# A change to a kernel

A Trainium2 kernel in raw Bass. Each change is traced through the code before it is run; then its result is given, and at the end why.

## The inputs

From the reference program:

~~~python
D_MODEL = 1024
BATCH = 1
SEQ = 1024
DEPTH = 2
DEC_BATCH = 8
DEC_SEQ = 1
PAST_LEN = 1024
PAGE_SIZE = 128
N_POOL_LAYERS = DEPTH // 2
N_ATTN_LAYERS = DEPTH - N_POOL_LAYERS
POOL_WINDOWS = (2, 4, 8, 16)
POOL_GROUP_W = D_MODEL // len(POOL_WINDOWS)
POOL_HIST = max(POOL_WINDOWS) - 1
D_FF = 2816
CONV_W = 3
ATTN_GROUPS = ((128, 1), (512, 4), (2048, 16))
N_GROUPS = len(ATTN_GROUPS)
HEADS_PER_GROUP = 8
HEAD_DIM = 64
ROT_DIM = HEAD_DIM // 4
ROPE_THETA = 500000.0
ATTN_BLOCK = 128
NORM_EPS = 1e-6
NEG_INF = -1e30
kernel_name = "yoco_pool_dilated_decoder_step"
_drawn_inputs = setup_inputs
def setup_inputs(seed: int = 0) -> dict:
    key = jax.random.key(seed)
    ks = jax.random.split(key, 22)
    f32 = jnp.float32
    def nrm(k, shape, s):
        return jax.random.normal(k, shape, f32) * s
    qkv_w = N_GROUPS * HEADS_PER_GROUP * HEAD_DIM
    out_w = HEADS_PER_GROUP * HEAD_DIM
    kv_shape = lambda win: (DEC_BATCH, min(win, PAST_LEN), 2, HEADS_PER_GROUP, HEAD_DIM)
    return {
        'x_prompt': nrm(ks[0], (BATCH, SEQ, D_MODEL), 1.0),
        'x_sample': nrm(ks[1], (DEC_BATCH, DEC_SEQ, D_MODEL), 1.0),
        'state_pool': nrm(ks[2], (N_POOL_LAYERS, DEC_BATCH, POOL_HIST, D_MODEL), 1.0),
        'state_conv': nrm(ks[3], (DEPTH, DEC_BATCH, CONV_W - 1, 2 * D_FF), 1.0),
        'cache_kv_w128': nrm(ks[4], kv_shape(ATTN_GROUPS[0][0]), 1.0),
        'cache_kv_w512': nrm(ks[5], kv_shape(ATTN_GROUPS[1][0]), 1.0),
        'cache_kv_w2048': nrm(ks[6], kv_shape(ATTN_GROUPS[2][0]), 1.0),
        'g_pool': 1.0 + nrm(ks[7], (N_POOL_LAYERS, D_MODEL), 0.05),
        'w_pool': nrm(ks[8], (N_POOL_LAYERS, len(POOL_WINDOWS), POOL_GROUP_W, POOL_GROUP_W), POOL_GROUP_W ** -0.5),
        'pool_scale': 1.0 + nrm(ks[9], (N_POOL_LAYERS, D_MODEL), 0.05),
        'g_ffn': 1.0 + nrm(ks[10], (DEPTH, D_MODEL), 0.05),
        'w_up': nrm(ks[11], (DEPTH, D_MODEL, 2 * D_FF), D_MODEL ** -0.5),
        'conv_w': nrm(ks[12], (DEPTH, CONV_W, 2 * D_FF), CONV_W ** -0.5),
        'conv_b': nrm(ks[13], (DEPTH, 2 * D_FF), 0.01),
        'w_down': nrm(ks[14], (DEPTH, D_FF, D_MODEL), D_FF ** -0.5),
        'g_kv': 1.0 + nrm(ks[15], (D_MODEL,), 0.05),
        'w_kv': nrm(ks[16], (D_MODEL, 2 * qkv_w), D_MODEL ** -0.5),
        'k_gain': 1.0 + nrm(ks[17], (HEAD_DIM,), 0.05),
        'g_attn': 1.0 + nrm(ks[18], (N_ATTN_LAYERS, D_MODEL), 0.05),
        'w_q': nrm(ks[19], (N_ATTN_LAYERS, D_MODEL, qkv_w), D_MODEL ** -0.5),
        'q_gain': 1.0 + nrm(ks[20], (N_ATTN_LAYERS, HEAD_DIM), 0.05),
        'w_o': nrm(ks[21], (N_ATTN_LAYERS, out_w, D_MODEL), out_w ** -0.5),
    }
def setup_inputs(seed=0):
    import zlib
    import numpy as np
    out = dict(_drawn_inputs(seed))
    spreads = {}
    factors = {'conv_b': 6.611, 'g_attn': 8.0, 'q_gain': 8.0}
    for name, (base, spread) in spreads.items():
        noise = np.random.default_rng([zlib.crc32(name.encode()), seed]).standard_normal(out[name].shape)
        drawn = base * np.exp(spread * noise) if base else spread * noise
        out[name] = jnp.asarray(drawn.astype(out[name].dtype))
    for name, factor in factors.items():
        out[name] = (out[name] * factor).astype(out[name].dtype)
    return out
~~~

## The kernel

This version passes the check below. Parts that the changes do not touch are left out, as marked.

~~~python
from contextlib import ExitStack
import numpy as np
import concourse.bass as bass
import concourse.mybir as mybir
P = 128
D = 1024
T = 1024
NS = 8
N = T + NS
NC = 3
NW = N // NC
HN = N // 2
HB = HN // 2
KH = D // P // 2
KC = D // P
# ... lines 16 to 26 left out
HEADS = 8
# ... lines 28 to 43 left out
def build(nc, a, o):
    with ExitStack() as ctx:
# ... lines 46 to 65 left out
        sq = sb("sq", [P, 2, 16 + N])
# ... lines 67 to 78 left out
        rtmp = sb("rtmp", [P, 4, 9])
# ... lines 80 to 111 left out
        phist = sb("phist", [NS * HIST, D], F32, r1)
# ... lines 113 to 134 left out
        yst = sb("yst", [P, 9, D], F32, r1)
# ... lines 136 to 172 left out
        xin = sb("xin", [P, 8, D], F32, r2)
        band = sb("band", [P, 2, 4, BW], F32, r2)
        xsin = sb("xsin", [NS, D], F32, r2)
# ... lines 176 to 196 left out
        sb("over_wo", [P, 8 * N + 8 * D], F32, r2)
# ... lines 198 to 212 left out
        woh = sb("woh", [P, 4, D], F32R, r2)
        wol = sb("wol", [P, 4, D], F32R, r2)
        r2.close()
        sq_flat = sq[:, :, :].rearrange("p s n -> p (s n)")
# ... lines 217 to 224 left out
        srow = sq[0:NS, 1, 512:512 + QW]
# ... lines 226 to 240 left out
        tsum = nc.dram_tensor("tsum", [DEPTH, 4, NF // 2, P, HN], F32, kind="Internal").ap()
# ... lines 242 to 245 left out
        in_id, in_ph, in_xs, in_v, in_ch = (sem(n) for n in ("in_id", "in_ph", "in_xs", "in_v", "in_ch"))
# ... lines 247 to 249 left out
        pro_v = sem("pro_v")
        pro_a = sem("pro_a")
        vec = sem("vec")
        ssq = sem("ssq")
# ... lines 254 to 267 left out
        class Split:
            def __init__(self, sq, acc):
                self.sq = sq
# ... lines 271 to 357 left out
        def wait(e, s, v):
            if not isinstance(v, int) or v > 0:
                e.wait_ge(s, v)
# ... lines 361 to 383 left out
        def high_done(L, b, k):
            return (xb_h, 7 * KH * L + SPLITS[L].index((b, k)) + 1)
        LOWS = [list(order) for order in SPLITS]
        LOWS[1].remove(("T2", 2))
        LOWS[1].insert(LOWS[1].index(("T1", 3)) + 1, ("T2", 2))
        def low_done(L, b, k):
            return (xb_l, 7 * KH * L + LOWS[L].index((b, k)) + 1)
        def sum_done(L, t, k):
            return (xb_t, 4 * KH * L + SUMS[L].index((t, k)) + 1)
        def spilled(L, d):
            return (x_dma[d % 4], 16 + 32 * L + 16 * (d // 4 + 1))
        def half(t, h):
            return t[..., h * HN:(h + 1) * HN]
        def xgain(L, d):
            return gT[:, G_FFN + KC * L + d:G_FFN + KC * L + d + 1]
        def sp_spill(sp, L, done, some):
            for i in some:
                d = XORDER[L][i]
                sp.wait_ge(done, i + 1 + (EARLY if L else 0))
                if d >= 4:
                    sp.wait_ge(*spilled(L, d - 4))
                sp.dma_start(xsp[d], x[:, d, :]).then_inc(x_dma[d % 4], 16)
        def square_at(i):
            return acc[:, :] if i % 3 == 2 else sq[:, i % 3, 0:N]
        def act_square(act, L, i, d):
            S = split[2 * L]
            if i >= 3:
                act.wait_ge(split_acc, S.acc + i - 2)
            to = square_at(i) if L == 0 else acc[:, :] if i == 0 else sq[:, i % 2, 0:N]
            nc.scalar.activation(to, x[:, d, :], ACT.Square).then_inc(split_sq, 1)
        def pe_squares(pe, d):
            pe.wait_ge(split_sq, split[0].sq + d + 1)
            pe_square_sums(pe, square_at(d), d == 0).then_inc(*((split_acc, 1) if d < KC - 1 else (f_sums, 1)))
        def pe_square_sums(pe, src, first):
            for i in range(9):
                mm = pe.matmul(ps[0:MT[i], 7, 256 + i:257 + i], src[:, i * P:i * P + MT[i]], ones[:, 0:1],
                               start=(first and i == 0), stop=True, skip_group_check=True)
            return mm
        def act_high(act, L, b, k):
            src, scale = {"B11": (half(x[:, k, :], 0), xgain(L, k)), "T1": (half(x[:, k, :], 0), xgain(L, k)),
                          "T2": (half(x[:, k, :], 0), -1.0), "B21": (half(x[:, KH + k, :], 0), xgain(L, KH + k)),
                          "B22": (half(x[:, KH + k, :], 1), 1.0), "T3": (half(x[:, k, :], 1), -1.0),
                          "T4": (half(x[:, KH + k, :], 0), -1.0)}[b]
            if b[0] == "T":
                act.wait_ge(*sum_done(L, int(b[1]), k))
            if b == "B22":
                act.wait_ge(xb_m, KH * L + k + 1)
            nc.scalar.activation(blocks[b][0][:, k, :], src, ACT.Copy, scale=scale).then_inc(xb_h, 1)
        def act_scaled(act, L, k):
            act.wait_ge(*spilled(L, KH + k))
            act.wait_ge(split_sq, split[2 * L].sq + XORDER[L].index(KH + k) + 1)
            r = half(x[:, KH + k, :], 1)
            nc.scalar.activation(r, r, ACT.Copy, scale=xgain(L, KH + k)).then_inc(xb_m, 1)
        def dve_low(v, L, b, k):
            src, scale = {"B11": (half(x[:, k, :], 0), xgain(L, k)), "T1": (half(x[:, k, :], 0), xgain(L, k)),
                          "T2": (half(x[:, k, :], 0), -1.0), "B21": (half(x[:, KH + k, :], 0), xgain(L, KH + k)),
                          "B22": (half(x[:, KH + k, :], 1), 1.0), "T3": (half(x[:, k, :], 1), -1.0),
                          "T4": (half(x[:, KH + k, :], 0), -1.0)}[b]
            hi, lo = (t[:, k, :] for t in blocks[b])
            v.wait_ge(*high_done(L, b, k))
            nc.vector.scalar_tensor_tensor(out=lo, in0=src, scalar=scale, in1=hi.bitcast(F32), op0=ALU.mult,
                                           op1=ALU.subtract).then_inc(xb_l, 1)
        def dve_sum(v, L, t, k):
            l0, r0 = half(x[:, k, :], 0), half(x[:, k, :], 1)
            l1, r1_ = half(x[:, KH + k, :], 0), half(x[:, KH + k, :], 1)
            if t == 1:
                v.wait_ge(*spilled(L, k))
                ins = nc.vector.tensor_tensor(l0, l0, r0, ALU.subtract)
            elif t == 2:
                v.wait_ge(xb_m, KH * L + k + 1)
                ins = nc.vector.scalar_tensor_tensor(out=l0, in0=l0, scalar=xgain(L, k), in1=r1_, op0=ALU.mult, op1=ALU.add)
            elif t == 3:
                v.wait_ge(xb_m, KH * L + k + 1)
                ins = nc.vector.scalar_tensor_tensor(out=r0, in0=r0, scalar=xgain(L, k), in1=r1_, op0=ALU.mult,
                                                     op1=ALU.subtract)
            else:
                v.wait_ge(*high_done(L, "T2", k))
                ins = nc.vector.scalar_tensor_tensor(out=l1, in0=l1, scalar=xgain(L, KH + k), in1=l0, op0=ALU.mult,
                                                     op1=ALU.subtract)
            ins.then_inc(xb_t, 1)
        def pool_split(g, S):
            for d in range(1, KC - 2):
                g.wait_ge(split_sq, S.sq + d + 1)
                if d >= 2:
                    g.wait_ge(split_acc, S.acc + d - 1)
                nc.gpsimd.tensor_tensor(acc[:, :], acc[:, :], sq[:, d % 2, 0:N], ALU.add).then_inc(split_acc, 1)
# ... lines 470 to 479 stand in the diff
                sp.dma_start(vC[g0:g0 + n, :], src.rearrange("l (c p) -> (l c) p", p=P)).then_inc(in_v, 16)
            sp.dma_start(vC[G_KV:G_KV + KC, :], a["g_kv"].rearrange("(c p) -> c p", p=P)).then_inc(in_v, 16)
            sp.dma_start(vB[:, :], a["conv_b"].rearrange("l (c p) -> (l c) p", p=P)).then_inc(in_v, 16)
            sp.dma_start(vA[:, :, :], a["conv_w"].rearrange("l j (c p) -> (l j c) p", p=P).rearrange(
                "(b q) p -> q b p", q=88)).then_inc(in_v, 16)
            sp.dma_start(band[:, :, :, :], a["band"]).then_inc(in_ph, 16)
            sp.dma_start(sel[:, :, :], a["sel"]).then_inc(in_ph, 16)
            sp.dma_start(sdiag[:, :, :], a["sdiag"]).then_inc(in_ph, 16)
            sp.dma_start(phist[:, :], a["state_pool"][0].rearrange("s h d -> (s h) d")).then_inc(in_ph, 16)
            sp.dma_start(stage[:, 1:3, :].rearrange("p s n -> p (s n)").rearrange("p (q e) -> p q e", e=256),
                         a["w_pool"][0].rearrange("g (k p) e -> p (g k) e", p=P)).then_inc(wp_in, 16)
            sp.dma_start(acc[:, 0:D], a["g_pool"][0].partition_broadcast(P)).then_inc(in_gb, 16)
            sp.dma_start(o["pool_sample"][0, :, 0:HIST - 1, :], a["state_pool"][0, :, 1:HIST, :]).then_inc(out_w, 16)
            for L in range(DEPTH):
                sp.dma_start(o["conv_sample"][L, :, 0, :], a["state_conv"][L, :, 1, :]).then_inc(out_w, 16)
        def sp_pool_tails(sp):
            sp.wait_ge(tl_p, 2)
            sp.dma_start(o["pool_prompt"][0, 0], rb[P - HIST:P, 0:D]).then_inc(tl_out, 16)
            sp.dma_start(o["pool_sample"][0, :, HIST - 1, :], sq[0:NS, 1, 0:D]).then_inc(tl_out, 16)
        def pe_start(pe):
            pe.wait_ge(in_id, 16)
            for g in range(16):
                if g >= 8:
                    pe.wait_ge(pro_v if g % 2 == 0 else pro_a, (g - 8) // 2 + 1)
                pe.wait_ge(x_dma[g // 4], 16)
                for i in range(4):
# ... lines 506 to 517 stand in the diff
            for i in range(3):
                mm = pe.transpose(ps[:, 1, 136 + 88 * i:224 + 88 * i], vA[:, i, :], ident[0:88, 0:88])
# ... lines 520 to 530 stand in the diff
                         ps[:, g % 8, :].rearrange("p (i n) -> p i n", i=4))]
            if g == 16:
                return [(x[:, :, T:N], ps[:, 0, 0:KC * NS].rearrange("p (i n) -> p i n", i=KC))]
            if g == 17:
                return [(gT[:, :], ps[:, 1, 0:48]), (cbT[:, :], ps[:, 1, 48:136]), (cwT[:, :], ps[:, 1, 136:400])]
            i0, i1 = CH * (g - 18), min(CH * (g - 17), 2 * NF)
            return [(convh[:, i0:i1, :], ps[:, 3 + g - 18, 0:32 * (i1 - i0)].rearrange("p (i n) -> p i n", n=32))]
        def newton(v, m, y, t, s, n, s_a, n_a):
            v.wait_ge(s_a, n_a)
            nc.vector.reciprocal(y, y).then_inc(s, 1)
            v.wait_ge(s, n + 1)
            nc.vector.tensor_tensor(t, y, y, ALU.mult).then_inc(s, 1)
            v.wait_ge(s, n + 2)
            nc.vector.scalar_tensor_tensor(out=t, in0=t, scalar=-0.5, in1=m, op0=ALU.mult, op1=ALU.mult).then_inc(s, 1)
            v.wait_ge(s, n + 3)
            nc.vector.scalar_tensor_tensor(out=y, in0=t, scalar=1.5, in1=y, op0=ALU.add, op1=ALU.mult).then_inc(s, 1)
            v.wait_ge(s, n + 4)
        def band_bank(c):
            return 3 + 2 * (c % 2)
        def mix_bank(d):
            return 3 if d == KC - 1 else 0
        def mixed(d):
# ... lines 553 to 559 stand in the diff
                v.wait_ge(pro_pe, 2 * t + 2)
                nc.vector.tensor_scalar(xin[:, t, :], xin[:, t, :], rtok[:, t:t + 1], None, ALU.mult).then_inc(scl, 1)
            def turned(g):
# ... lines 563 to 584 stand in the diff
                v.wait_ge(bd, c + 1)
                v.wait_ge(dif_h, c + 1)
                b = band_bank(c)
                nc.vector.scalar_tensor_tensor(
                    out=dl[:, c % 4, 0:T].rearrange("p (b n) -> p b n", b=2), in0=ps[:, b:b + 2, :],
                    scalar=gT[:, G_POOL + c:G_POOL + c + 1],
                    in1=dh[:, c % 4, 0:T].bitcast(F32).rearrange("p (b n) -> p b n", b=2), op0=ALU.mult,
                    op1=ALU.subtract).then_inc(dif_l, 1)
            def low_samples(c):
                v.wait_ge(ds_h, c + 1)
                nc.vector.tensor_tensor(dl[:, c % 4, T:N], hsum[:, c, :], dh[:, c % 4, T:N].bitcast(F32),
                                        ALU.subtract).then_inc(ds_l, 1)
            def samples():
                v.wait_ge(ds_pe, 1)
                nc.vector.tensor_tensor(hsum[:, :, :], ps[:, 7, 0:KC * NS].rearrange("p (c s) -> p c s", c=KC),
                                        gT[:, G_POOL:G_POOL + KC].unsqueeze(2).to_broadcast([P, KC, NS]),
                                        ALU.mult).then_inc(ds_v, 1)
                v.wait_ge(ds_v, 1)
                nc.vector.tensor_tensor(hsum[:, :, :], hsum[:, :, :],
                                        ps[:, 7, KC * NS:2 * KC * NS].rearrange("p (c s) -> p c s", c=KC),
                                        ALU.add).then_inc(ds_v, 1)
            def add(d):
                v.wait_ge(pool_pe, d + 1)
# ... lines 608 to 615 stand in the diff
            low_samples(0)
            low_samples(1)
            for c in range(2, KC):
                low(c)
                low_samples(c)
                add(c - 2)
                if c == 3:
                    dve_w0(v, ffn[0], "A11")
                if c == 4:
                    v.wait_ge(tl_out, 32)
                    dve_w0_sums(v, ffn[0])
                if c > 4:
                    dve_low(v, 0, "B11", c - 5)
                    dve_sum(v, 0, 1, c - 5)
                if c > 5:
                    dve_low(v, 0, "T1", c - 6)
            add(6)
            dve_low(v, 0, "B11", 3)
            dve_sum(v, 0, 1, 3)
            dve_low(v, 0, "T1", 2)
            add(7)
            dve_low(v, 0, "T1", 3)
            dve_blocks(v, 0)
        def pool_start(g):
            nc.gpsimd.memset(ones[:, :], 1.0).then_inc(set0, 1)
            nc.gpsimd.memset(rtmp[:, 3, :], 1.0).then_inc(set0, 1)
            g.wait_ge(in_gb, 16)
            g.wait_ge(scl, 9)
            g.wait_ge(ssq, 9)
            nc.gpsimd.tensor_tensor(rb[:, 0:D], xin[:, 7, :], acc[:, 0:D], ALU.mult).then_inc(tl_p, 1)
            nc.gpsimd.tensor_tensor(sq[0:NS, 1, 0:D], xsin[:, :], acc[0:NS, 0:D], ALU.mult).then_inc(tl_p, 1)
        def act_start(act):
            def root(t0, t1, n):
                act.wait_ge(rn, n)
                nc.scalar.activation(rtok[:, t0:t1], rtmp[:, 0, t0:t1], ACT.Sqrt).then_inc(rn_a, 1)
            def turned(g, s):
                act.wait_ge(pro_pe, g + 1)
# ... lines 653 to 669 stand in the diff
            act.wait_ge(wp_in, 16)
            nc.scalar.activation(wh[:, 1:3, :], stage[:, 1:3, :], ACT.Copy).then_inc(wp_h, 1)
            def high(c):
                act.wait_ge(bd, c + 1)
                b = band_bank(c)
                wait(act, pool_pe, 2 * (c // 2) - 2)
                nc.scalar.activation(dh[:, c % 4, 0:T].rearrange("p (b n) -> p b n", b=2), ps[:, b:b + 2, :], ACT.Copy,
                                     scale=gT[:, G_POOL + c:G_POOL + c + 1]).then_inc(dif_h, 1)
            def high_samples(c):
                act.wait_ge(ds_v, 2)
                nc.scalar.activation(dh[:, c % 4, T:N], hsum[:, c, :], ACT.Copy).then_inc(ds_h, 1)
            def first_blocks(d):
                act.wait_ge(pool_x, d + 1)
                act_square(act, 0, d, d)
                if d < KH:
                    act_high(act, 0, "B11", d)
            act.wait_ge(vec, 3)
            high(0)
            high(1)
            high_samples(0)
            high_samples(1)
            high(2)
            high_samples(2)
            act.wait_ge(wp_l, 1)
            act_w0(act, ffn[0], "A11")
            high(3)
            high_samples(3)
            high(4)
            high_samples(4)
            act.wait_ge(tl_out, 32)
            for c in range(5, KC):
                first_blocks(c - 5)
                high(c)
                high_samples(c)
                if c > 5:
                    act_high(act, 0, "T1", c - 6)
            first_blocks(3)
            act_high(act, 0, "T1", 2)
            act.wait_ge(bd, KC)
            first_blocks(4)
            act_scaled(act, 0, 0)
            act_high(act, 0, "T1", 3)
            act_w0(act, ffn[0], "s31")
            first_blocks(5)
            act_scaled(act, 0, 1)
            act_w0(act, ffn[0], "s2")
            first_blocks(6)
            act_scaled(act, 0, 2)
            act_w0(act, ffn[0], "A12")
            act.wait_ge(pool_pe, KC)
            for k in range(3):
                act_high(act, 0, "T2", k)
            first_blocks(7)
            act_scaled(act, 0, 3)
            act_blocks(act, ffn[0], split[0])
        def pe_pool(pe):
            def pw(t, at):
                return t[:, 1 + at // 1024, at % 1024:at % 1024 + P]
            def windows(c):
# ... lines 729 to 738 stand in the diff
                for t in range(8):
                    if c == 0:
                        pe.wait_ge(scl, t + 1)
                    tok, k = xin[:, t, c * P:(c + 1) * P], 1 if t else 0
                    at = t % 4 * P
                    width = P if t in (3, 7) else P + halo
                    mm = pe.matmul(ps[:, b + t // 4, at:at + width], tok, band[:, k, w, 0:width], start=(t == 0),
                                   stop=(t in (3, 7)), skip_group_check=True)
                    if t == 3:
                        pe.matmul(ps[:, b + 1, 0:halo], tok, band[:, k, w, P:P + halo], start=True, stop=False,
                                  skip_group_check=True)
                mm.then_inc(bd, 1)
            def samples():
                pe.wait_ge(scl, 9)
                pe.wait_ge(pro_a, 8)
                for c in range(KC):
                    pe.matmul(ps[:, 7, c * NS:(c + 1) * NS], xsin[:, c * P:(c + 1) * P], sdiag[:, c // 2, :],
                              start=True, stop=True)
                for c in range(KC):
                    mm = pe.matmul(ps[:, 7, (KC + c) * NS:(KC + c + 1) * NS], phist[:, c * P:(c + 1) * P], sel[:, c // 2, :],
                                   start=True, stop=True)
                mm.then_inc(ds_pe, 1)
            def mix(d):
                g, e = d // 2, d % 2
                pe.wait_ge(dif_l, 2 * g + 2)
                if d == 0:
                    pe.wait_ge(wp_l, 1)
                    pe.wait_ge(vec, 3)
                    pe.wait_ge(pro_v, 9)
                wait(pe, pool_x, min(d, 6))
                pe.wait_ge(ds_l, 2 * g + 2)
                parts = []
                for k in range(2):
                    at = (2 * g + k) * 256 + e * P
                    parts += three(pw(wh, at), pw(wl, at), dh[:, (2 * g + k) % 4, :], dl[:, (2 * g + k) % 4, :])
                if d == KC - 1:
                    pe.wait_ge(dif_l, KC)
                group(pe, mix_bank(d), parts).then_inc(pool_pe, 1)
            pe.wait_ge(in_ph, 16 * 4)
            windows(0)
            windows(1)
            samples()
            for c in range(2, KC):
                windows(c)
                mix(c - 2)
                if c >= 6:
                    pe_squares(pe, c - 6)
            mix(6)
            pe_squares(pe, 2)
            mix(7)
            pe_squares(pe, 3)
        def up_src(L, half_, part, f):
            w = a["w_up"][L].rearrange("(k p) n -> p k n", p=P)
            return w[:, KH * part:KH * part + KH, bass.ds(f * P + half_ * F, P)]
        def paired(L, i):
            return i == 6 or (L == 1 and i in (3, 5))
        def steps_before(L, i):
            return sum(NP - 2 if paired(L, j) else NP - 1 for j in range(i))
        def step_done(S, n):
            i, p = n // NP, n % NP
            if p < NP - 2 or (p == NP - 2 and not paired(S.L, i)):
                return (f_dn, S.dn + steps_before(S.L, i) + p + 1)
            return (f_fin, S.fin + KH * (i + 1))
        def slot_of(n):
            return 4 + n if n < 4 else n % 4
        def quadrant(t, i, d):
            D1, h = TARGETS[i]
            return half(t[:, KH * D1 + d, :], h)
        def product_done(S, f, name):
            if name == "P1":
                return S.pr + 1 if isinstance(f, int) and f == 0 else S.pr + 8 if isinstance(f, int) and f == 1 else 7 * f + (S.pr - 1)
            if isinstance(f, int) and f == 0:
                return S.pr + {"P5": 2, "P6": 3, "P2": 4, "P7": 5, "P3": 6, "P4": 7}[name]
            if isinstance(f, int) and f == NF - 1 and name in ("P3", "P4"):
                return S.pr + 7 * f + {"P4": 6, "P3": 7}[name]
            return 7 * f + (S.pr + {"P5": 2, "P6": 3, "P2": 4, "P7": 5, "P3": 7, "P4": 8}[name])
        def copied(S, f, name):
            return 5 * f + (S.cp + {"e1": 1, "u2": 2, "C11": 3, "U3": 4, "C21": 5}[name])
        def weights(S, f, name):
            return 4 * f + (S.lo - 4 + {"A11": 1, "s31": 2, "s24": 3, "A12": 4}[name])
        def sums_of(S, f, name):
            return 3 * f + (S.sum + {"s31": 1, "s2": 2, "s4": 3}[name])
        W0 = {"A11": 1, "s31": 2, "s2": 3, "A12": 4, "A22": 5, "s4": 6}
        AH, AL = slice(0, 512), slice(512, 1024)
        def bank2(b):
            return ps[:, b:b + 2, 0:HB]
        def cols2(t):
            return t.rearrange("p (c n) -> p c n", c=2)
        def sp_down(sp, L, S, n):
            i, p = n // NP, n % NP
            name, slot = PRODUCTS[i], slot_of(n)
            w = a["w_down"][L]
            r0, r1_ = slice(p * P, (p + 1) * P), slice((NP + p) * P, (NP + p + 1) * P)
            wsrc = {"P1": w[r0, AH], "P4": w[r1_, AL], "P2": w[r1_, AH]}.get(name)
            if wsrc is None:
                wsrc = wsum[L, {"P5": 0, "P6": 1, "P7": 2, "P3": 3}[name], r0, :]
            if name in ("P1", "P3", "P2"):
                xsrc = half(gs[L, p if name == "P1" else NP + p], 0 if name == "P3" else 1)
            else:
                xsrc = tsum[L, {"P5": 0, "P6": 1, "P7": 2, "P4": 3}[name], p]
            if n >= 4:
                sp.wait_ge(f_dl, S.dl + 2 * n - 6)
            if n == 4:
                sp.wait_ge(f_sum, sums_of(S, NF - 1, "s2"))
            if n == 6:
                sp.wait_ge(f_lo, weights(S, NF - 1, "A12"))
            if i in (1, 3):
                sp.wait_ge(sums_in, summed(L, max(NP + p + 1, W_ROUND[p] + 3) if i == 1 else NP + p + 5))
            sp.dma_start(dwr[slot], wsrc).then_inc(f_wd_in[n % 4], 16)
            if n == 5:
                sp.wait_ge(f_a, S.ab + NF)
            if n == 7:
# ... lines 851 to 944 left out
        def dve_blocks(v, L):
# ... lines 946 to 986 left out
            nc.vector.tensor_scalar(rtmp[:, 0, 0:8], ps[:, 7, 256:264], 1.0 / D, EPS, ALU.mult, ALU.add).then_inc(f_r, 1)
            nc.vector.tensor_scalar(rtmp[0:NS, 0, 8:9], ps[0:NS, 7, 264:265], 1.0 / D, EPS, ALU.mult, ALU.add).then_inc(f_r, 1)
# ... lines 989 to 992 left out
            newton(v, rtmp[:, 0, :], rtok[:, :], rtmp[:, 2, :], f_r, S.r + 4, f_ra, S.ra + 1)
# ... lines 994 to 1024 left out
        def act_blocks(act, S, Sx):
# ... lines 1026 to 1052 left out
            nc.scalar.activation(rtok[:, :], rtmp[:, 0, :], ACT.Sqrt).then_inc(f_ra, 1)
            act_high(act, L, "T4", 3)
            act_high_w(act, wa[:, 0, :], stage[:, 0, AH], (f_up_in[0], S.up_in + 64))
            act_high_w(act, w31[:, 0, :], sq[:, 0, 0:1024], (f_sum, sums_of(S, 1, "s31")))
# ... lines 1057 to 1062 left out
            act_high_w(act, w24[:, 0, :], sq[:, 1, 0:1024], (f_sum, sums_of(S, 1, "s4")))
# ... lines 1064 to 1078 left out
        def pe_ffn(pe, L, S, Sx, done):
            def first0(name):
                pe.wait_ge(f_s0l, S.s0 + W0[name])
            def kept_squares(i, *signal):
                pe.wait_ge(split_sq, Sx.sq + i + 1)
                pe_square_sums(pe, sq[:, i % 2, :], False).then_inc(*signal)
# ... lines 1085 to 1236 left out
        def tail_out(q):
            i = TAIL_ORDER.index(q)
            return ps[0:CT * NP, 6 + i % 2, 0:P]
        def pe_conv_tails(pe, S, some):
            for q in some:
                i = TAIL_ORDER.index(q)
# ... lines 1243 to 1252 left out
        def act_conv_tails(act, L, S, some):
            for q in some:
                i = TAIL_ORDER.index(q)
# ... lines 1256 to 1259 left out
            for q in some:
                i = TAIL_ORDER.index(q)
                act.wait_ge(f_ct, S.ct + i + 1)
                act.dma_start(cts[L, q].rearrange("c j n -> (c j) n"), ctm[:, q, :]).then_inc(ct_out, 16)
        def dve_w_s31(v, S, f):
            for i in range(2):
                v.wait_ge(f_up_in[i], 32 * f + (S.up_in + 32))
            dve_s31(v, sq[:, 0, 0:1024])
        def dve_w_low31(v, S, f):
            dve_low_w(v, w31[:, 1, :], sq[:, 0, 0:1024], w31[:, 0, :], (f_hi, weights(S, f, "s31")), f_lo)
        def dve_w_s24(v, S, f):
            v.wait_ge(f_sum, sums_of(S, f, "s31"))
            nc.vector.tensor_tensor(sq[:, 1, 0:512], sq[:, 0, 512:1024], stage[:, 0, AH], ALU.add).then_inc(f_sum, 1)
            v.wait_ge(f_sum, sums_of(S, f, "s2"))
            nc.vector.tensor_tensor(sq[:, 1, 512:1024], sq[:, 1, 0:512], stage[:, 1, AH], ALU.add).then_inc(f_sum, 1)
# ... lines 1275 to 1309 left out
        def dve_ffn(v, L, S):
            def body(f, last):
                dve_norm(v, S, ua, 0, f - 1)
                dve_low_w(v, w24[:, 1, :], sq[:, 1, 0:1024], w24[:, 0, :], (f_hi, weights(S, f, "s24")), f_lo)
# ... lines 1314 to 1385 left out
        def pool_sums(q, L, S):
# ... lines 1387 to 1394 left out
            for it in range(SUM_ROUNDS):
# ... lines 1396 to 1403 left out
                for lag in W_LAGS:
                    if it - lag not in W_ROUND:
                        continue
                    a1, a2, s1, s2, s3, s4 = blocks_of(W_ROUND.index(it - lag))
# ... lines 1408 to 1421 left out
                for lag in T_LAGS:
# ... lines 1423 to 1425 left out
                    t1, t2, t3, t4 = (tsum[L, i, p] for i in range(4))
                    if lag == 0:
                        copy(t1, half(gs[L, p], 1))
                        copy(t3, gneg[L, p])
                    elif lag == 1:
                        add(t1, gneg[L, p])
                    elif lag == NP:
                        copy(t2, t1)
# ... lines 1434 to 1440 left out
        def act_split_quad(act, S, Sx, i, d):
# ... lines 1442 to 1447 left out
            to = acc if j in (0, 4) else sq[:, d % 2, 0:N]
            nc.scalar.activation(half(to, TARGETS[i][1]), quadrant(x, i, d), ACT.Square).then_inc(split_sq, 1)
# ... lines 1450 to 1456 left out
        def pool_quads(g, Sx):
            for i in (3, 4, 5, 6):
                for d in range(KH):
# ... lines 1460 to 1462 left out
                    g.wait_ge(split_sq, Sx.sq + j + 1)
                    if added(j - 1):
                        g.wait_ge(split_acc, Sx.acc + added(j - 1))
                    nc.gpsimd.tensor_tensor(half(acc, h), half(acc, h), half(sq[:, d % 2, 0:N], h), ALU.add).then_inc(split_acc, 1)
# ... lines 1467 to 1499 left out
        def act_ffn(act, L, S):
# ... lines 1501 to 1518 left out
            def body(f, last, tails, h=1):
# ... lines 1520 to 1534 left out
                if not last:
                    act_high_w(act, w31[:, 0, :], sq[:, 0, 0:1024], (f_sum, sums_of(S, f + 1, "s31")))
                    negated(f - 1, h)
                    act.wait_ge(f_pr, product_done(S, f, "P3"))
                    act_high_w(act, w24[:, 0, :], sq[:, 1, 0:1024], (f_sum, sums_of(S, f + 1, "s4")))
# ... lines 1540 to 1616 left out
        def sp_project(sp):
# ... lines 1618 to 1623 left out
            def body(g, last):
                for u in range(3):
                    for t in range(9):
                        G = 27 * g + 9 * u + t
                        M = MT[t]
# ... lines 1629 to 1691 left out
        def act_project(act):
# ... lines 1693 to 1695 left out
            nc.scalar.activation(rtok[:, :], rtmp[:, 0, :], ACT.Sqrt).then_inc(pj_a, 1)
# ... lines 1697 to 1699 left out
            def body(g, last):
                for u in range(3):
                    for t in range(9):
                        for m in pieces_at(u, t, last):
                            pj_piece(act, g, m, True)
                        M, G = MT[t], 27 * g + 9 * u + t
                        if u != 2:
# ... lines 1707 to 1713 left out
                            nc.scalar.activation(sq[0:M, 0, 0:QW], srow if t == 8 else ps[0:M, t % 3, :], ACT.Square,
# ... lines 1715 to 1725 left out
        def dve_project(v):
            v.wait_ge(pj_n, 1)
            nc.vector.tensor_scalar(rtmp[:, 0, 0:8], ps[:, 7, 0:8], 1.0 / D, EPS, ALU.mult, ALU.add).then_inc(pj_v, 1)
            nc.vector.tensor_scalar(rtmp[0:NS, 0, 8:9], ps[0:NS, 7, 8:9], 1.0 / D, EPS, ALU.mult, ALU.add).then_inc(pj_s, 1)
            newton(v, rtmp[:, 0, :], rtok[:, :], rtmp[:, 2, :], pj_v, 1, pj_a, 1)
# ... lines 1731 to 1740 left out
            def body(g, last):
                for u in range(3):
                    for t in range(9):
# ... lines 1744 to 1747 left out
                        M, G = MT[t], 27 * g + 9 * u + t
# ... lines 1749 to 1764 left out
                        else:
# ... lines 1766 to 1768 left out
                            nc.vector.tensor_reduce(ms, sq[0:M, 0, 0:QW].rearrange("p (h e) -> p h e", h=HEADS), AX.X,
# ... lines 1770 to 1799 left out
        def pool_project(q):
# ... lines 1801 to 1811 left out
            for g in range(GROUPS):
                for u in (0, 1):
                    for t in range(9):
# ... lines 1815 to 1817 left out
                        t1 = sq[0:M, 1, 0:2 * half].rearrange("p (h e) -> p h e", h=HEADS)
                        t2 = sq[0:M, 1, 2 * half:4 * half].rearrange("p (h e) -> p h e", h=HEADS)
# ... lines 1820 to 1824 left out
                        nc.gpsimd.tensor_tensor(t1, row[:, :, 0:16], per_head(rot[0:M, 0, t, :], 16), ALU.mult).then_inc(pj_r, 1)
# ... lines 1826 to 1830 left out
                        nc.gpsimd.tensor_tensor(row[:, :, 0:16], t1, t2, ALU.add).then_inc(pj_r, 1)
# ... lines 1832 to 2047 left out
        def pe_attention(pe):
# ... lines 2049 to 2052 left out
            def turn_q(s):
                pe.wait_ge(at_q[s % 2], moved(s, 2))
                wait(pe, at_tc, 2 * s)
# ... lines 2056 to 2088 left out
            def turn_p(i):
# ... lines 2090 to 2092 left out
                wait(pe, at_pb, wides(i - 1))
# ... lines 2094 to 2099 left out
            def outputs(i):
                s = i // 2
                pe.wait_ge(at_pa, i + 1)
                wait(pe, at_pb, wides(i))
# ... lines 2104 to 2124 left out
            def weights(t, second):
# ... lines 2126 to 2131 left out
                wait(pe, mg_m, MULTS * t + (2 * second if t < 7 else 0))
# ... lines 2133 to 2205 left out
        def dve_attention(v):
            def turned(s, k):
                v.wait_ge(at_tp, 2 * s + 1 + k)
                nc.vector.tensor_copy(kT[:, s % 3, :] if k else qT[:, s % 2, :], ps[:, 7, :]).then_inc(at_tc, 1)
# ... lines 2210 to 2266 left out
            for i in range(NH + 4):
# ... lines 2268 to 2271 left out
                if i // 2 + 1 < NSTEP and (i % 2 or i < 2 * LOCAL):
                    turned(i // 2 + 1, i % 2)
# ... lines 2274 to 2315 left out
        def dve_new_keys(v, g):
            tmp = om1[0:NS, :]
            if g < GROUPS:
# ... lines 2319 to 2321 left out
                wait(v, sm_new, 2 * g)
# ... lines 2323 to 2350 left out
        def act_attention(act):
            def exponentials(i):
# ... lines 2353 to 2357 left out
                for j in range(4):
                    h = 4 * (i % 2) + j
                    ins = nc.scalar.activation(prob[:, i % 2, j * n:(j + 1) * n], src[:, j % 2, j // 2, :], ACT.Exp,
                                               bias=stats[:, h:h + 1], accum_out=stats[:, HEADS + h:HEADS + h + 1])
# ... lines 2362 to 2370 left out
            for i in range(NH + 2):
# ... lines 2372 to 2393 left out
                if i == H_SM:
                    act.wait_ge(sm_st, 1)
                    nc.scalar.activation(sall, ps[0:64, 5, 0:SK], ACT.Exp, bias=stat[:, 0:1],
                                         accum_out=stat[:, 1:2]).then_inc(sm_e, 1)
        def pool_attention(q):
# ... lines 2399 to 2420 left out
            for t in range(7):
                widen(t + 1)
                own = osb[:, t % 3, :, :]
                for second in range(2):
                    q.wait_ge(mg_m, MULTS * t + 3 + second)
                    wait(q, mg_s, SUMS_M * t + second)
# ... lines 2427 to 2634 left out
_OUTS = {
    "y_prompt": (1, T, D), "y_sample": (NS, 1, D), "pool_prompt": (1, 1, HIST, D), "pool_sample": (1, NS, HIST, D),
# ... lines 2637 to 2652 left out
~~~

## The check

Each version is built for the chip and then run in the instruction-level simulator with its race detector on. The run must end, and the outputs must be finite and agree with the reference within bounds. A version can fail by a data race, a semaphore race, a deadlock, NaN or inf, wrong values, a read of memory that it has not written, or a refusal by the build. The simulator fills memory that was never written with NaN and refuses most reads of bytes that still belong to an earlier tile. The race detector takes semaphore waits and drains, with what follows from them, as order. Queue order serves between TensorE's matmuls and transposes, except in the row-tile case below; on another engine it does not order a compute instruction's write after an earlier compute instruction's read, whatever the distance. It also counts as data races, when nothing orders them, two engines on one PSUM bank and 32-partition quadrant, reads included; two matmuls from different row tiles of one tiling mode into one bank and quadrant; and two Pool instructions in which different Q7 cores both read or both write the same 16 partitions, the cores being counted from each operand's start partition. A wait on an engine's compute instruction covers its earlier compute instructions. Most reads of SBUF or PSUM bytes last written under another tensor's name are refused, padding included.

## Change 1, to the kernel above

~~~diff
--- before.py
+++ after.py
@@ -470,10 +470,10 @@
         CH = 16
         def sp_start(sp):
             sp.dma_start(ident[:, :], a["ident"]).then_inc(in_id, 16)
+            sp.dma_start(xsin[:, :], a["x_sample"].rearrange("s o d -> (s o) d")).then_inc(in_xs, 16)
             for i in range(4):
                 sp.dma_start(xin[:, 2 * i:2 * i + 2, :], a["x_prompt"][0, 2 * i * P:(2 * i + 2) * P, :].rearrange(
                     "(t p) d -> p t d", p=P)).then_inc(x_dma[i], 16)
-            sp.dma_start(xsin[:, :], a["x_sample"].rearrange("s o d -> (s o) d")).then_inc(in_xs, 16)
             sp.dma_start(chin[:, :], a["state_conv"].rearrange("l s j f -> (l s j) f")).then_inc(in_ch, 16)
             for g0, n, src in ((G_POOL, KC, a["g_pool"]), (G_SCALE, KC, a["pool_scale"]), (G_FFN, 2 * KC, a["g_ffn"]),
                                (G_ATTN, KC, a["g_attn"])):
@@ -506,12 +506,12 @@
                     d = 4 * (g % 2) + i
                     mm = pe.transpose(ps[:, g % 8, i * P:(i + 1) * P], xin[:, g // 2, d * P:(d + 1) * P], ident[:, :])
                 mm.then_inc(pro_pe, 1)
-            pe.wait_ge(pro_v, 5)
+            pe.wait_ge(pro_v, copied_v(8))
             pe.wait_ge(in_xs, 16)
             for d in range(KC):
                 mm = pe.transpose(ps[:, 0, d * NS:(d + 1) * NS], xsin[:, d * P:(d + 1) * P], ident[0:NS, 0:NS])
             mm.then_inc(pro_pe, 1)
-            pe.wait_ge(pro_a, 5)
+            pe.wait_ge(pro_v, copied_v(9))
             pe.wait_ge(in_v, 16 * 7)
             pe.transpose(ps[:, 1, 0:48], vC[:, :], ident[0:48, 0:48])
             pe.transpose(ps[:, 1, 48:136], vB[:, :], ident[0:88, 0:88])
@@ -520,11 +520,17 @@
             mm.then_inc(pro_pe, 1)
             pe.wait_ge(in_ch, 16)
             for q in range(3):
-                pe.wait_ge(*((pro_v, 7) if q == 1 else (pro_a, 6 + q // 2)))
+                pe.wait_ge(pro_v, copied_v(11 + q))
                 for i in range(CH * q, min(CH * (q + 1), 2 * NF)):
                     c = i - CH * q
                     mm = pe.transpose(ps[:, 3 + q, 32 * c:32 * c + 32], chin[:, i * P:(i + 1) * P], ident[0:32, 0:32])
                 mm.then_inc(pro_pe, 1)
+        COPY_V = (0, 2, 4, 6, 8, 9, 10, 11, 12, 13, 14, 19, 16)
+        COPY_A = (1, 3, 5, 7, 15, 18, 20)
+        def copied_v(g):
+            return COPY_V.index(g) + 1
+        def copied_a(g):
+            return COPY_A.index(g) + 1
         def pro_copy(g):
             if g < 16:
                 return [(x[:, 4 * (g % 2):4 * (g % 2) + 4, (g // 2) * P:(g // 2 + 1) * P],
@@ -553,7 +559,7 @@
             return ps[:, mix_bank(d):mix_bank(d) + 3, 0:NW]
         def dve_start(v):
             def stats(t0, t1, n, k):
-                v.wait_ge(ssq, t1)
+                v.wait_ge(ssq, min(t1 + 1, 9))
                 nc.vector.tensor_scalar(rtmp[:, 0, t0:t1], rtmp[:, 3, t0:t1], 1.0 / D, EPS, ALU.mult, ALU.add).then_inc(rn, 1)
                 newton(v, rtmp[:, 0, t0:t1], rtok[:, t0:t1], rtmp[:, 2, t0:t1], rn, n + 1, rn_a, k)
             def scaled(t):
@@ -563,22 +569,21 @@
                 v.wait_ge(pro_pe, g + 1)
                 for dst, src in pro_copy(g):
                     nc.vector.tensor_copy(dst, src).then_inc(pro_v, 1)
-            for g in range(0, 12, 2):
+            for g in COPY_V[0:7]:
                 turned(g)
             stats(0, 4, 0, 1)
-            for t in range(2):
+            for t in range(4):
                 scaled(t)
-            turned(12)
-            scaled(2)
-            turned(14)
-            scaled(3)
+                turned(COPY_V[7 + t])
             stats(4, 9, 5, 2)
-            for t in range(4, 8):
-                scaled(t)
+            scaled(4)
+            scaled(5)
+            turned(19)
+            scaled(6)
+            scaled(7)
             v.wait_ge(pro_pe, 17)
             nc.vector.tensor_scalar(xsin[:, :], xsin[:, :], rtok[0:NS, 8:9], None, ALU.mult).then_inc(scl, 1)
             turned(16)
-            turned(19)
             v.wait_ge(wp_h, 1)
             nc.vector.tensor_tensor(wl[:, 1:3, :], stage[:, 1:3, :], wh[:, 1:3, :].bitcast(F32), ALU.subtract).then_inc(wp_l, 1)
             def low(c):
@@ -608,8 +613,8 @@
                 nc.vector.scalar_tensor_tensor(out=cols3(x[:, d, :]), in0=mixed(d), scalar=gT[:, G_SCALE + d:G_SCALE + d + 1],
                                                in1=cols3(x[:, d, :]), op0=ALU.mult, op1=ALU.add).then_inc(pool_x, 1)
             v.wait_ge(vec, 3)
-            v.wait_ge(pro_v, 9)
-            v.wait_ge(pro_a, 8)
+            v.wait_ge(pro_v, copied_v(16))
+            v.wait_ge(pro_a, copied_a(15))
             low(0)
             low(1)
             samples()
@@ -653,17 +658,18 @@
                 for dst, src in pro_copy(g):
                     nc.scalar.activation(dst, src, ACT.Copy).then_inc(s, 1)
             act.wait_ge(set0, 2)
+            act.wait_ge(in_xs, 16)
+            nc.scalar.activation(sq[0:NS, 0, 0:D], xsin[:, :], ACT.Square, accum_out=rtmp[0:NS, 3, 8:9]).then_inc(ssq, 1)
             for t in range(8):
                 act.wait_ge(x_dma[t // 2], 16)
-                wait(act, ssq, t)
+                act.wait_ge(ssq, t + 1)
                 nc.scalar.activation(sq[:, 0, 0:D], xin[:, t, :], ACT.Square, accum_out=rtmp[:, 3, t:t + 1]).then_inc(ssq, 1)
-                turned(2 * t + 1, pro_a)
-                if t == 4:
+                if t < 4:
+                    turned(2 * t + 1, pro_a)
+                if t == 5:
                     root(0, 4, 1)
-            act.wait_ge(in_xs, 16)
-            act.wait_ge(ssq, 8)
-            nc.scalar.activation(sq[0:NS, 0, 0:D], xsin[:, :], ACT.Square, accum_out=rtmp[0:NS, 3, 8:9]).then_inc(ssq, 1)
             root(4, 9, 6)
+            turned(15, pro_a)
             turned(17, vec)
             turned(18, pro_a)
             turned(20, pro_a)
@@ -729,10 +735,10 @@
                 w, b = c // 2, band_bank(c)
                 halo = WINDOWS[w] - 1
                 if c == 0:
-                    pe.wait_ge(pro_a, 9)
-                    pe.wait_ge(pro_v, 10)
+                    pe.wait_ge(pro_a, copied_a(18))
+                    pe.wait_ge(pro_v, copied_v(19))
                 if c == 1:
-                    pe.wait_ge(pro_a, 10)
+                    pe.wait_ge(pro_a, copied_a(20))
                 if c >= 2:
                     pe.wait_ge(dif_h, c - 1)
                     pe.wait_ge(dif_l, c - 1)
~~~

### Trace

**Step 1. The hunks in order.**
- `sp_start`: the `xsin` load moves ahead of the `xin` loads (`in_xs`, `x_dma`).
- `pe_start`: the waits before groups 16 to 20 become `copied_v(8)`, `copied_v(9)`, `copied_v(11 + q)`. PSUM banks 0, 1, 3, 4, 5.
- New `COPY_V`, `COPY_A`, `copied_v`, `copied_a`: the copies of groups 9, 11, 13 move from ScalarE to VectorE.
- `stats`: the `ssq` threshold becomes `min(t1 + 1, 9)`.
- `dve_start`: new order of copies, statistics and scalings on `pro_v`, `scl`.
- Before `low(0)`: waits `copied_v(16)`, `copied_a(15)`.
- `act_start`: the `xsin` square runs first, `turned` runs only for t < 4, root at t == 5, and `turned(15)` comes after the second root.
- `windows`: waits `copied_a(18)`, `copied_v(19)`, `copied_a(20)`.

**Step 2. Load order.** The `xsin` DMA has its own semaphore `in_xs` at 16. Both `pe.wait_ge(in_xs, 16)` and the new `act.wait_ge(in_xs, 16)` name it. DMAs complete independently, and each reader waits on the full count, so the move changes no order that a reader relies on.

**Step 3. Counts of the copy tables.** `COPY_V` = (0, 2, 4, 6, 8, 9, 10, 11, 12, 13, 14, 19, 16), so `copied_v` gives 8→5, 9→6, 10→7, 11→8, 12→9, 13→10, 14→11, 19→12, 16→13. `COPY_A` = (1, 3, 5, 7, 15, 18, 20), so 15→5, 18→6, 20→7. `pro_copy` returns one pair for every group but 17, whose three copies count on `vec`. So `pro_v` ends at 13 and `pro_a` at 7.

The old order gave ScalarE 1, 3, 5, 7, 9, 11, 13, 15, 18, 20, which ended `pro_a` at 10.

**Step 4. PE waits in `pe_start`.** Groups 8 to 15 wait `(g - 8) // 2 + 1`. Group 8 waits `pro_v` 1 (copy 0), group 14 `pro_v` 4 (copy 6), group 9 `pro_a` 1 (copy 1), group 15 `pro_a` 4 (copy 7). The first four entries of each table agree with these. Group 16 goes to bank 0, last read by copy 8, and `pro_v` 5 is copy 8. Group 17 goes to bank 1, last read by copy 9, at `pro_v` 6. Groups 18, 19, 20 go to banks 3, 4, 5, released by copies 11, 12, 13 at 8, 9, 10. These banks are ordered.

**Step 5. The `ssq` chain.** ScalarE squares `xsin` first (`ssq` 1), then tile t waits t + 1 and raises it to t + 2. Tiles 0 to 3 are done at 5, which is `min(4 + 1, 9)`; the second call takes min(10, 9) = 9, everything. Is `rtmp[0:NS, 3, 8:9]` written before its read? The Pool memset is covered by `act.wait_ge(set0, 2)`, and the second `stats` waits 9. The scaling of `xin` tiles 0 to 3 follows the square through that 5, and the transposes through `pro_pe, 2 * t + 2`. The `xsin` scaling follows `ssq` 9 and `pro_pe` 17.

**Step 6. Can the prologue block on itself?** VectorE copies 0, 2, 4, 6, 8, 9, 10 and then waits `ssq` 5. ScalarE copies 1, 3, 5, 7 within t = 0 to 3, so PE groups up to 15 are released. At t = 4 ScalarE only squares. At t = 5 it squares and runs `root(0, 4, 1)`, needing `rn` 1, which VectorE gives after `ssq` 5. Root 1 raises `rn_a` to 1 and `newton` takes `rn` to 5. The next `stats` gives `rn` 6 after `ssq` 9, reached without VectorE help once t = 7 is done. `root(4, 9, 6)` follows, then copy 15. VectorE's `turned(19)` needs `pro_pe` 20. Group 19 needs `pro_v` 9 (copy 12), done before, and group 18 needs `pro_v` 8. No cycle here.

**Step 7. Windows 0 and 1.** `windows(0)` writes banks 3 and 4. It waits `pro_a` 6, which ScalarE reaches with copies 15 and 18, and `pro_v` 12, which covers 19 and 14. `windows(1)` writes banks 5 and 6 and waits `pro_a` 7, copy 20, with copy 14 already covered. `mm.then_inc(bd, 1)` fires for both. At this point `pro_a` stands at its final value, 7.

**Step 8. `samples()` on PE.** The order in `pe_pool` is `windows(0)`, `windows(1)`, `samples()`. The latter begins

`pe.wait_ge(scl, 9)`
`pe.wait_ge(pro_a, 8)`

and no hunk touches it. Before the change, 8 was copy 15, the last reader of bank 7, which the sample matmuls write. Copy 15 is now `pro_a` 5, as `copied_a(15)` says in the VectorE hunk. Can anything lift `pro_a` to 8? ScalarE's increments: four in the loop (`if t < 4: turned(2 * t + 1, pro_a)`), then `turned(15, pro_a)`, `turned(18, pro_a)`, `turned(20, pro_a)`. That is seven. `turned(17, vec)` adds to `vec`, and VectorE's `turned` adds to `pro_v`. No other increment of `pro_a` is printed, and the old waits peaked at 10, exactly its old ScalarE total. The wait for 8 is never met.

**Step 9. Who stalls with it.** PE stops before `mm.then_inc(ds_pe, 1)`. VectorE does `low(0)`, `low(1)`, then `samples()` at `v.wait_ge(ds_pe, 1)` and stops. ScalarE does `high(0)`, `high(1)`, then `high_samples(0)` at `act.wait_ge(ds_v, 2)`, an increment behind VectorE's stop. All three compute queues hang.

**Step 10. The other stale constant.** `mix` at d == 0 still has `pe.wait_ge(pro_v, 9)`, which meant copy 16 and now means copy 12. Could mix(0) write bank 0 while copy 16 reads it? The line `pe.wait_ge(dif_l, 2 * g + 2)` asks for 2, and VectorE raises `dif_l` only after its own `v.wait_ge(pro_v, copied_v(16))`, so 13 stands behind it. Bank 1 is covered by `vec` 3. This constant is loose yet harmless, and is not reached anyway.

**Step 11. Weighing.** The races looked for in the prologue close: bank reuse by the `copied_v` waits, `xin` and `xsin` by `ssq` and `pro_pe`. The unmet `pro_a` 8 in PE `samples()` is certain on every schedule, and nothing in the printed lines before it fails. The forecast is a hang: PE waits for an eighth `pro_a` increment when only seven exist.

Verdict before the run: it deadlocks (chance of passing: 3 in 100).

### Result

The version deadlocked.

~~~text
DeadlockException: Deadlock detected!
simulate(): machine quiescent with 48 timeline(s) still parked — deadlock:
  core 0 I-1560: parked on SemWait { wait: SyncWait { sync_type: semaphore, id: 169, ant_name: Some("f_kept"), wait_mode: sem_ge_imm, wait_value: Some(32), wait_reg: None }, receive_overhead_ns: 8 }
  core 0 I-16483: parked on SemWait { wait: SyncWait { sync_type: semaphore, id: 124, ant_name: Some("ds_pe"), wait_mode: sem_ge_imm, wait_value: Some(1), wait_reg: None }, receive_overhead_ns: 7 }
  core 0 I-2881: parked on SemWait { wait: SyncWait { sync_type: semaphore, id: 125, ant_name: Some("ds_v"), wait_mode: sem_ge_imm, wait_value: Some(2), wait_reg: None }, receive_overhead_ns: 8 }
[cut]
~~~

## Trying a fix

Step 8 found it: `pro_a` 8 against seven increments. The message shows VectorE at `ds_pe` 1 and ScalarE at `ds_v` 2, as in step 9; `f_kept` 32 is likely downstream. PE's line is cut. Step 10's stale `pro_v` 9 gets its name too.

~~~diff
--- before.py
+++ after.py
@@ -757,5 +757,5 @@
             def samples():
                 pe.wait_ge(scl, 9)
-                pe.wait_ge(pro_a, 8)
+                pe.wait_ge(pro_a, copied_a(15))
                 for c in range(KC):
                     pe.matmul(ps[:, 7, c * NS:(c + 1) * NS], xsin[:, c * P:(c + 1) * P], sdiag[:, c // 2, :],
@@ -771,5 +771,5 @@
                     pe.wait_ge(wp_l, 1)
                     pe.wait_ge(vec, 3)
-                    pe.wait_ge(pro_v, 9)
+                    pe.wait_ge(pro_v, copied_v(16))
                 wait(pe, pool_x, min(d, 6))
                 pe.wait_ge(ds_l, 2 * g + 2)
~~~

`copied_a(15)` is 5, reachable, and still guards bank 7 behind its last prologue reader. `copied_v(16)` is 13, the final `pro_v` count, reached before VectorE starts `low(0)`, so `mix(0)` cannot block on it. No tile or increment changes. What remains is a race that the hang hid or a stale count in a left-out line; the printed bank, `ssq` and `scl` orders close, so passing is likely. Chance of passing: 90 in 100.

The patched version passed the check.

The run confirms that the hang is gone and that the check finds no other fault in the patched version; the patched version was not run on a chip. The patch cures the fault and gives up no overlap or part of the change. The `copied_v(16)` hunk adds nothing new, since `dif_l` already stood behind that count, and no run tested it alone. It only raises a count, which cannot end a hang, so the `copied_a(15)` hunk ended it. That `f_kept` is downstream remains a guess at left-out lines.

## Why change 1 failed

The rule comes from the code: when producers leave a semaphore or change their order on it, each count waited for must still be reachable, and must still cover what it guards unless another wait, a drain or other order that the check takes does. Before the change, copy 15 was the eighth of ten `pro_a` increments, so the literal 8 was both reachable and exactly the release of bank 7. The Trainium skill's page on debugging hangs lists unsatisfiable semaphore waits as a hang cause, so a chip would hang too (not run).

The trace in hindsight. Step 8 decided it, and step 9 predicted the two parked waits that the message shows on VectorE and ScalarE. Recounted, the deciding counts of steps 3 and 4 hold.

Step 10 closed the second stale count through `dif_l`. The failing run stopped before `mix(0)` and the patched version names the count, so neither run tests that closing with the old 9 in place.

To carry over. When increments move from one semaphore to another, or change their order on one, total the new increments and recheck the count of every wait on the semaphores concerned, including those in functions that the change leaves untouched.
